# Hybrid attention and gated-recurrence layer with a Strassen-style feed-forward block

A Trainium2 kernel in Tile, and a series of changes to it. Each change is traced through the code, then its result is given.

The kernel runs one layer on 1,024 tokens of 1,024 channels: a norm, eight attention heads, four gated recurrent heads, an output projection, a second norm, a gated feed-forward block and a final norm. `Ring` streams weights through five raw slots, and each piece is split into F32R `hi` and `lo` tiles, so that a product becomes three matmuls. Generators interleave the work: `Fill` feeds projections between `score_steps` and `value_steps`, and a list of timed `steps` places the recurrence and `attn_norm`. PE is scheduled manually and keeps program order, while instructions of the other engines follow Tile's data dependencies, slot releases and the few `pin` calls. PSUM tags `mm`, `s`, `o` and `t` have two banks each in the first phase, and most `hg` tags have one slot.

## The inputs

The reference program's inputs, by name, type and shape:

~~~text
x: float32 [1, 1024, 1024]
norm1_g: float32 [1, 1024]
w_in: float32 [1, 1024, 3584]
attn_norm_g: float32 [1, 512]
hgrn_norm_g: float32 [1, 512]
hgrn_lb_logits: float32 [2, 512]
w_out: float32 [1, 1024, 1024]
norm2_g: float32 [1, 1024]
w_up: float32 [1, 1024, 5632]
conv_w: float32 [1, 3, 2816]
conv_b: float32 [1, 2816]
w_down: float32 [1, 2816, 1024]
final_norm_g: float32 [1024]
~~~

## The kernel

This version passes the check below. Parts that the changes do not touch are left out, as marked.

~~~python
import math
from contextlib import ExitStack
from itertools import islice
import concourse.bass as bass
import concourse.tile as tile
from concourse import mybir
from concourse._compat import with_exitstack
from concourse.masks import make_identity
F32 = mybir.dt.float32
F32R = mybir.dt.float32r
I32 = mybir.dt.int32
AF = mybir.ActivationFunctionType
ALU = mybir.AluOpType
PSUM = bass.MemoryType.PSUM
P = 128
SEQ = 1024
DM = 1024
NCT = DM // P
H2 = 512
NH = 8
DH = 64
NG = 4
NFF = 22
EPS = 1e-6
KS = 4
NPAIR = 10
BIG = 1e30
V_G1 = 0
V_AG = 8
V_HG = 12
V_LB = 16
V_G2 = 24
V_CW = 32
V_CB = V_CW + 3 * NFF
V_GF = V_CB + NFF
V_N = V_GF + 8
def f32(ap):
    return ap.bitcast(F32)
class Ring:
    def __init__(self, nc, pool, plan, tag="w", raws=5, depth=5, low=None):
        self.nc, self.pool, self.tag = nc, pool, tag
        self.RAWS, self.DEPTH, self.low = raws, depth, low or nc.gpsimd
        self.plan, self.at, self.live, self.n = list(plan), 0, {}, 0
        self.raws = 0
        self.aside = {}
        self.on_vector = ()
        self.order = self.pin = lambda ins: ins
        self.high = nc.scalar.copy
    def raw(self, src=None):
        t = self.pool.tile([P, H2], F32, tag=f"raw{self.tag}", name=f"raw{self.tag}{self.raws}", bufs=self.RAWS)
        self.raws += 1
        if src is not None:
            t = t[:, : src.shape[-1]]
            self.order(self.nc.sync.dma_start(t, src))
        return t
    def fill(self, count=99):
        while count and self.at < len(self.plan):
# ... lines 58 to 68 left out
            else:
                self.n += 1
                hi = self.pool.tile([P, H2], F32R, tag=f"{self.tag}hi", name=f"{self.tag}hi{i}", bufs=self.DEPTH)
                lo = self.pool.tile([P, H2], F32R, tag=f"{self.tag}lo", name=f"{self.tag}lo{i}", bufs=self.DEPTH)
# ... lines 73 to 75 left out
            self.live[key] = (hi, lo)
    def get(self, key):
        return self.live[key]
    def done(self, key):
        del self.live[key]
        self.n -= key not in self.aside
        self.fill()
class Mix:
    def __init__(self, nc, w):
        self.nc, self.w, self.g1 = nc, w, None
    def part(self, i):
        return self.w[:, H2 * i : H2 * (i + 1)]
    def a11(self, ring):
        self.g0, self.v0, self.v1 = (ring.raw(self.part(i)) for i in range(3))
        return self.g0
    def s1(self, ring):
        self.s = ring.raw()
        self.nc.vector.tensor_add(self.s, self.v0, self.v1)
        self.nc.vector.tensor_sub(self.v0, self.g0, self.v0)
        return self.s
    def s2(self, ring):
        self.nc.vector.tensor_sub(self.s, self.s, self.g0)
        return self.s
    def s3(self, ring):
        return self.v0
    def a12(self, ring):
        if self.g1 is None:
            self.g1 = ring.raw(self.part(3))
        return self.g1
    def s4(self, ring):
        self.nc.vector.tensor_sub(self.s, self.a12(ring), self.s)
        return self.s
    def a22(self, ring):
        return self.v1
class DownMix:
    def __init__(self, nc, pool, w, k, s, t, r, order):
        self.nc, self.pool, self.w, self.k, self.order = nc, pool, w, k, order
        self.s, self.t, self.r = s, t, r
    def load(self, f, i, t):
        self.order(self.nc.sync.dma_start(t, self.w[2 * self.k + f, :, i * H2 : (i + 1) * H2]))
        return t
    def a22(self, ring):
        self.s = self.load(1, 1, self.s)
        return self.s
    def s1(self, ring):
        self.load(0, 1, self.t)
        self.nc.vector.tensor_add(self.s, self.t, self.s)
        return self.s
    def a11(self, ring):
        self.load(0, 0, self.r)
        return self.r
    def s3(self, ring):
        self.nc.vector.tensor_sub(self.t, self.r, self.t)
        return self.t
    def s2(self, ring):
        self.nc.vector.tensor_sub(self.s, self.s, self.r)
        return self.s
    def a12(self, ring):
        self.load(1, 0, self.r)
        return self.r
    def s4(self, ring):
        self.nc.vector.tensor_sub(self.s, self.r, self.s)
        return self.s
class Fill:
    def __init__(self):
        self.q, self.credit = [], 0.0
    def add(self, *gens):
        self.q += gens
    def run(self, us=1e9):
        self.credit += us
        while self.q and self.credit > 0:
            c = next(self.q[0], None)
            if c is None:
                self.q.pop(0)
            else:
                self.credit -= c
        if us > 1e6:
            self.credit = 0.0
@with_exitstack
def hybrid_kernel(ctx: ExitStack, tc: tile.TileContext, xT, w_qk, w_tok, w_hg, w_out, w_up,
                  w_down, vecs, amask, hmask, out):
    nc = tc.nc
    PE, DVE, ACT, POOL = nc.tensor, nc.vector, nc.scalar, nc.gpsimd
    ctx.enter_context(tc.manual_schedule(engines={mybir.EngineType.PE}))
    def pool(name, side, **kw):
        return tc.tile_pool(name=name, bufs=1, side=side, reuse_waits="tile", **kw)
    cpool = ctx.enter_context(pool("const", "left"))
    ringp = ctx.enter_context(pool("ring", "left"))
    vec = cpool.tile([P, V_N], F32, name="vec")
    nc.scalar.dma_start(vec, vecs)
    ACT.preload_act_table_set("natural_log_exp_and_others")
    ones_r = cpool.tile([P, P], F32R, name="ones")
    ones = f32(ones_r)
    lb = cpool.tile([P, 96], F32, name="lb")
    epool = ctx.enter_context(pool("eps", "right"))
    eps_ = epool.tile([P, 120], F32, name="eps")
    epst = eps_[:, 0:1]
    rv_cm = pool("rv", "right")
    rv = rv_cm.__enter__()
    ident = rv.tile([P, P], F32, name="ident")
    R1T = rv.tile([P, P], F32, name="R1T")
    DVE.memset(ones, 1.0)
    DVE.memset(eps_, EPS)
    make_identity(nc, ident)
    halves = [slice(0, H2), slice(H2, SEQ)]
    plan = []
    def want(key, src):
        plan.append(((key, 0), src[:, 0:H2]))
        plan.append(((key, 1), src[:, H2 : 2 * H2]))
    def want_tok(key, g):
        for i in range(4):
            plan.append(((key, i), w_tok[g, i // 2, :, (i % 2) * H2 : (i % 2 + 1) * H2]))
    def want_iv(i):
        def piece(c):
            def load(ring):
                t = ring.raw()
                w = w_tok[2:4, c // 4, :, (c % 4) * 256 : (c % 4 + 1) * 256]
                ring.order(nc.sync.dma_start(t.rearrange("p (g n) -> p g n", g=2), w.rearrange("g p n -> p g n")))
                return t
            return load
        for c in range(NCT):
            plan.append(((("iv", i), c), piece(c)))
    def want_hg(kind, h):
        want((kind, h), w_hg[4 * {"hq": 0, "hf": 1, "hg": 2}[kind] + h])
# ... lines 200 to 214 left out
    HG = [(x, h, hf, hf == 1) for h in range(2) for x in ("hf", "hq", "hg") for hf in range(2)]
# ... lines 216 to 223 left out
    def out_order(hf, d):
        order = [(p, e) for p in range(2) for e in (d, d + 1)]
        return sorted(order, key=lambda x: x[1]) if (hf, d) == (0, 0) else order
    for hf in range(2):
        for d in range(0, NCT, 2):
            for part, e in out_order(hf, d):
                plan.append(((("out", hf, e), part), w_out[e, :, part * H2 : (part + 1) * H2]))
    def part(f, i):
        return w_up[f, :, H2 * i : H2 * (i + 1)]
    for f in range(NFF):
        if f < 2:
            plan += [((x, f), part(f, i)) for x, i in (("a11", 0), ("a12", 3), ("a21", 1), ("a22", 2))]
        else:
            m = Mix(nc, w_up[f])
            xs = ("a11", "a12", "s1", "s2", "s3", "s4", "a22") if f == 2 else ("a11", "s1", "s2", "s3", "a12", "s4", "a22")
            plan += [((x, f), getattr(m, x)) for x in xs]
    ring = Ring(nc, ringp, plan)
    ring.on_vector = [("qk", 0), ("qk", 1), "V0"]
    def col(j):
        return vec[:, j : j + 1]
    def rstd(y, ms, t, ss, inv):
        ACT.activation(t, ss, AF.Ln, bias=epst, scale=inv)
        ACT.activation(y, t, AF.Exp, scale=-0.5)
        DVE.tensor_scalar(ms, ss, inv, EPS, op0=ALU.mult, op1=ALU.add)
        DVE.tensor_mul(t, y, y)
        DVE.scalar_tensor_tensor(ms, t, -0.5, ms, op0=ALU.mult, op1=ALU.mult)
        DVE.scalar_tensor_tensor(y, ms, 1.5, y, op0=ALU.add, op1=ALU.mult)
        return y
    def rstd_part(y, t, ss, inv):
        ACT.activation(t, ss, AF.Ln, bias=epst, scale=inv)
        ACT.activation(y, t, AF.Exp, scale=-0.5)
        ACT.activation(t, y, AF.Square)
        DVE.scalar_tensor_tensor(t, ss, EPS / inv, t, op0=ALU.add, op1=ALU.mult)
        DVE.scalar_tensor_tensor(y, t, -3.0 / inv, y, op0=ALU.add, op1=ALU.mult)
        return y
    def parts_of(x, tile):
        hi, lo = tile("hi"), tile("lo")
        ACT.copy(hi, x)
        DVE.tensor_sub(lo, x, f32(hi))
        return hi, lo
    def sum_parts(ps, parts):
        for i, x in enumerate(parts):
            PE.matmul(ps, ones_r, x, start=(i == 0), stop=(i == len(parts) - 1))
    def rtile(name, dt=F32):
        return rv.tile([P, H2], dt, tag="r", name=name, bufs=8)
    def vtile(shape, dt, name):
        return rv.tile(shape, dt, tag="v", name=name, bufs=2)
    u_cm = pool("u", "left")
    up_ = u_cm.__enter__()
    uhi = up_.tile([P, NCT, SEQ], F32R, name="uhi")
    ulo = up_.tile([P, NCT, SEQ], F32R, name="ulo")
    R1 = up_.tile([P, SEQ], F32, name="R1")
    ps1_cm = pool("ps1", "left", space=PSUM)
    ps1 = ps1_cm.__enter__()
    def bank(tag, name):
        return ps1.tile([P, H2], F32, tag=tag, name=name, bufs=2)
    at_cm = pool("at", "right")
    at = at_cm.__enter__()
    TB = 3
    def aside(i):
        return tuple(at.tile([P, H2], F32R, tag=x, name=f"{x}w{i}", bufs=TB) for x in ("th", "tl"))
    ring.aside = {(("qk", 1), i): aside for i in range(2)}
    ring.aside["a12", 1] = None
    warm = bank("mm", "warm")
    def busy(n):
        for _ in range(n):
            PE.matmul(warm[:, :P], ones, ones, start=True, stop=True)
    busy(8)
    between = {(("qk", 0), 0, 0): (4, 1), (("qk", 0), 0, 1): (2, 0)}
    pin = tc.keep_in_program_order
    xts = {hf: vtile([P, NCT, H2], F32, f"xt{hf}") for hf in range(2)}
    def load_x(hf, c):
        pin(nc.sync.dma_start(xts[hf][:, c], xT[c, :, halves[hf]]))
    sums = {}
    def scale_x(hf, c):
        t = halves[hf]
        x = xts[hf][:, c]
        pin(ACT.mul(uhi[:, c, t], x, col(V_G1 + c)))
        pin(DVE.scalar_tensor_tensor(ulo[:, c, t], x, col(V_G1 + c), f32(uhi[:, c, t]), op0=ALU.mult, op1=ALU.subtract))
    squares = {}
    def square_x(hf, c, order=lambda ins: ins):
        sq = squares[hf, c] = rtile(f"sq{hf}_{c}")
        order(ACT.activation(sq, xts[hf][:, c], AF.Square))
    def sum_x(hf, c, order=lambda ins: ins):
        if c == 1:
            sums[hf] = squares[hf, 0]
        order(DVE.tensor_add(sums[hf], sums[hf], squares[hf, c]))
    def rms1(hf):
        ss = bank("t", f"ss{hf}")
        PE.matmul(ss, ones, sums[hf], start=True, stop=True)
        st = bank("t", f"sst{hf}")
        for i in range(4):
            PE.matmul(st[:, i : i + 1], sums[hf][:, i * P : (i + 1) * P], ones[:, 0:1], start=True, stop=True)
        rstd(R1[:, halves[hf]], rtile(f"ms{hf}"), rtile(f"rt{hf}"), ss, 1.0 / DM)
        tm = rv.tile([P, 64], F32, name=f"rst{hf}")
        rstd(R1T[:, 4 * hf : 4 * hf + 4], tm[:, 0:4], tm[:, 4:8], st[:, 0:4], 1.0 / DM)
    ring.order = ring.pin = pin
    load_x(0, 0)
    ring.high = DVE.tensor_copy
    ring.fill(1)
    ring.high = ACT.copy
    scale_x(0, 0)
    load_x(0, 1)
# ... lines 327 to 332 left out
    for c in range(4, NCT):
# ... lines 334 to 336 left out
        if c > 4:
            sum_x(0, c - 4, pin)
    for c in range(NCT):
        load_x(1, c)
        scale_x(1, c)
        if c < 4:
            square_x(0, 4 + c, pin)
            sum_x(0, 4 + c, pin)
    ring.order = ring.pin = lambda ins: ins
    for v, n, inv in ((V_AG, 4, 1.0 / 512), (V_HG, 4, 1.0 / P), (V_G2, 8, 1.0 / DM), (V_GF, 8, 1.0 / DM)):
        POOL.tensor_scalar(vec[:, v : v + n], vec[:, v : v + n], -0.5 * inv, 0.0, op0=ALU.mult, op1=ALU.add)
    def dense(key, hf, evac, last, tag="mm"):
        t = halves[hf]
        ps = bank(tag, f"p{key}{hf}".translate({ord(x): "_" for x in "(', )"}))
        for c in range(NCT):
            hi, lo = ring.get((key, c // 4))
            s = slice((c % 4) * P, (c % 4 + 1) * P)
            b = between.get((key, hf, c), (0, 0))
            PE.matmul(ps, hi[:, s], uhi[:, c, t], start=(c == 0), stop=False)
            busy(b[0])
            PE.matmul(ps, hi[:, s], ulo[:, c, t], start=False, stop=False)
            PE.matmul(ps, lo[:, s], uhi[:, c, t], start=False, stop=(c == NCT - 1))
            busy(b[1])
            if last and c % 4 == 3:
                ring.done((key, c // 4))
            yield 0.65
        evac(ps)
    def tok(key, t, evac, last, tag="mm"):
        ps = bank(tag, f"p{key}_{t}")
        tk = slice(t * P, (t + 1) * P)
        for c in range(NCT):
            hi, lo = ring.get((key, c // 2))
# ... lines 369 to 391 left out
    def tok_pair(i, evac, lag=2):
        ps = {}
        for k in range(NCT + lag):
            for e in range(2):
                c = k - e * lag
                if not 0 <= c < NCT:
                    continue
                if c == 0:
                    ps[e] = bank("mm", f"piv{i}_{e}")
                hi, lo = ring.get((("iv", i), c))
                tk = slice((2 * i + e) * P, (2 * i + e + 1) * P)
                PE.matmul(ps[e], uhi[:, c, tk], hi, start=(c == 0), stop=False)
                PE.matmul(ps[e], uhi[:, c, tk], lo, start=False, stop=False)
                PE.matmul(ps[e], ulo[:, c, tk], hi, start=False, stop=(c == NCT - 1))
                if e:
                    ring.done((("iv", i), c))
                yield 0.65
                if c == NCT - 1:
                    evac(2 * i + e, ps[e])
# ... lines 411 to 414 left out
    if True:
        mask = at.tile([P, SEQ], F32, name="mask")
        nc.sync.dma_start(mask, amask)
        NQ = 2
        kls = []
        for i in range(NQ):
            kl = at.tile([P, SEQ], F32R, name=f"kl{i}")
            POOL.memset(f32(kl[64:128]), 0.0)
            kls.append(kl)
        qk = {}
        def qk_half(h, hf, last, tag="mm"):
            t = halves[hf]
            def evac(ps):
                if hf == 0:
                    qk[h] = (at.tile([P, SEQ], F32R, tag="qs", name=f"qs{h}", bufs=NQ),
                             at.tile([P, SEQ], F32R, tag="kh", name=f"kh{h}", bufs=NQ), kls[h % NQ])
                qs, kh, kl = qk[h]
                x = at.tile([P, H2], F32, tag="x", name=f"x{h}_{hf}")
                DVE.tensor_mul(x, ps, R1[:, t])
                ACT.mul(qs[0:64, t], x[0:64], DH ** -0.5)
                ACT.copy(kh[64:128, t], x[64:128])
                DVE.tensor_copy(kh[0:64, t], x[64:128])
                DVE.scalar_tensor_tensor(qs[64:128, t], x[0:64], DH ** -0.5, f32(qs[0:64, t]),
                                         op0=ALU.mult, op1=ALU.subtract)
                DVE.tensor_sub(kl[0:64, t], x[64:128], f32(kh[64:128, t]))
            return dense(("qk", h), hf, evac, last, tag)
        def qk_block(h):
            return [qk_half(h, 0, False), qk_half(h, 1, True)]
        def v_evac(g):
            def evac(t, ps):
                if g not in vs:
                    vs[g] = vtile([P, 8, 4, P], F32R, f"v{g}")
                dst = vs[g][:, t]
                src = ps[:, :256].rearrange("p (h e) -> p h e", h=4)
                ACT.mul(dst[:, :, 0:64], src, R1T[:, t : t + 1])
                DVE.scalar_tensor_tensor(dst[:, :, 64:128], src, R1T[:, t : t + 1], f32(dst[:, :, 0:64]),
                                         op0=ALU.mult, op1=ALU.subtract)
            return evac
        def score_steps(h, j):
            Ps = []
            qs, kh, kl = qk[h]
            for i in range(2):
                qb = 2 * j + i
                n = (qb + 1) * P
                Pt = at.tile([P, (5 + i + 2 * (j % 2)) * P], F32, tag=f"P{j % 2}{i}", name=f"P{h}_{qb}")
                st = at.tile([P, 16], F32, tag="st", name=f"st{h}_{qb}", bufs=8)
                Ps.append(Pt)
                for k0 in range(0, n, H2):
                    w = min(n, k0 + H2) - k0
                    S = bank("s", f"S{h}_{qb}_{k0}")
                    q = qs[:, qb * P : (qb + 1) * P]
                    PE.matmul(S[:, :w], q, kh[:, k0 : k0 + w], start=True, stop=False)
                    PE.matmul(S[:, :w], q, kl[:, k0 : k0 + w], start=False, stop=True)
                    m = SEQ - n + k0
                    DVE.tensor_tensor_reduce(Pt[:, k0 : k0 + w], S[:, :w], mask[:, m : m + w], -1.0, BIG * 3,
                                             op0=ALU.add, op1=ALU.min, accum_out=st[:, k0 // H2 : k0 // H2 + 1])
                    if k0 + w == n:
                        if k0:
                            DVE.tensor_tensor(st[:, 0:1], st[:, 0:1], st[:, 1:2], op=ALU.min)
                        ACT.activation(Pt[:, :n], Pt[:, :n], AF.Exp, bias=st[:, 0:1], scale=-1.0, accum_out=st[:, 2:3])
                        DVE.reciprocal(st[:, 3:4], st[:, 2:3])
                        for s0 in range(0, n, H2):
                            e = Pt[:, s0 : min(n, s0 + H2)]
                            POOL.tensor_scalar(e, e, st[:, 3:4], 1.0, op0=ALU.mult, op1=ALU.mult)
                    yield Ps
        pending = []
        def value_steps(h, j, Ps):
            A, B = Ps
            O = bank("o", f"O{h}_{j}")
            V = vs[h // 4]
            parts = {}
            def tr(i):
                T = bank("t", f"T{h}_{j}_{i}")
                last = i == j
                k0, k1 = slice(2 * i * P, (2 * i + 1) * P), slice((2 * i + 1) * P, (2 * i + 2) * P)
                PE.transpose(T[:, 0:128], A[:, k0], ident)
                PE.transpose(T[:, 128:256], B[:, k0], ident)
                if not last:
                    PE.transpose(T[:, 256:384], A[:, k1], ident)
                    PE.transpose(T[:, 384:512], B[:, k1], ident)
                    n = 512
                else:
                    PE.transpose(T[:, 256:384], B[:, k1], ident)
                    n = 384
                th = at.tile([P, H2], F32R, tag="th", name=f"th{h}_{j}_{i}", bufs=TB)
                tl = at.tile([P, H2], F32R, tag="tl", name=f"tl{h}_{j}_{i}", bufs=TB)
                ACT.copy(th[:, :n], T[:, :n])
                DVE.tensor_sub(tl[:, :n], T[:, :n], f32(th[:, :n]))
                parts[i] = th, tl
            def pv(i):
                th, tl = parts.pop(i)
                last = i == j
                v0, v1 = V[:, 2 * i, h % 4, :], V[:, 2 * i + 1, h % 4, :]
                PE.matmul(O[:, 0:256], v0, th[:, 0:256], start=(i == 0), stop=False)
                PE.matmul(O[:, 0:256], v0, tl[:, 0:256], start=False, stop=False)
                o_, m_ = (O[:, 0:256], slice(256, 512)) if not last else (O[:, 128:256], slice(256, 384))
                PE.matmul(o_, v1, th[:, m_], start=False, stop=False)
                PE.matmul(o_, v1, tl[:, m_], start=False, stop=last)
            def end():
                ot = at.tile([64, 256], F32, tag="ot", name=f"ot{h}_{j}", bufs=2)
                ACT.copy(ot, O[64:128, 0:256])
                r0 = 64 * (h % 2)
                DVE.tensor_add(raw[h // 2, j // 2][r0 : r0 + 64, (j % 2) * 256 : (j % 2 + 1) * 256], O[0:64, 0:256], ot)
            for i in range(j + 1):
                tr(i)
                yield
                pending.append((pv, i, end if i == j else None))
                if len(pending) > 2:
                    late_pv()
                    yield
        def late_pv():
            pv, i, end = pending.pop(0)
            pv(i)
            if end:
                end()
        def iv_evac(t, ps):
            nonlocal iv
            if iv is None:
                iv = vtile([P, 8, 512], F32, "iv")
            ACT.mul(iv[:, t], ps, R1T[:, t : t + 1])
        lo4, hi4, all8 = range(4), range(4, 8), range(8)
        v0 = [tok("V0", t, v_evac(0), t == 7, "mm" if t > 1 else "s") for t in all8]
        pairs = [[qk_half(h, hf, hf == 1, "o" if hf else "mm") for h in range(2)] for hf in range(2)]
        for h in (0, 0, 1, 1):
# ... lines 539 to 550 left out
        for c in range(NCT):
            square_x(1, c)
            if c:
                sum_x(1, c)
        fill.add(*v0[:3])
        fill.run()
        ring.on_vector = [(x, h) for x in ("hf", "hq", "hg") for h in range(NG)]
        ring.on_vector += [(("out", 1, d), i) for d in range(NCT) for i in range(2)]
        for Ps in score_steps(0, 0):
            pass
        fill.add(v0[3])
        fill.run()
        rms1(1)
        for c in range(4):
            for hf in range(2):
                raw[c, hf] = rtile(f"raw_{c}_{hf}")
        fill.add(v0[4])
        fill.run()
        ivs = [tok_pair(i, iv_evac) for i in range(4)]
        beside = {
            0: v0[5:] + [two("V1", 0, v_evac(1))],
            1: qk_block(2) + [two("V1", 1, v_evac(1))],
            2: qk_block(3) + [two("V1", 2, v_evac(1))],
# ... lines 574 to 577 left out
            7: [ivs[2], ivs[3]],
        }
        cost = {h: 4.8 * (4 if h in (5, 6) else 3) for h in range(NH)}
        cost[NH - 1] = 12.8
        for h in range(NH):
            fill.add(*beside[h])
            for j in range(4):
                nxt = (h, j + 1) if j < 3 else (h + 1, 0)
                sc = score_steps(*nxt) if nxt[0] < NH else iter(())
                n_sc = 0 if nxt[0] == NH else (2 if nxt[1] < 2 else 4)
                va = value_steps(h, j, Ps)
                n_va = 2 * j + 2
                share = cost[h] / 4 / (n_sc + n_va)
                nPs = None
                k = 0
                if (h, j) == (NH - 1, 3):
                    fill.run(1.6)
                while True:
                    got = next(sc, None)
                    nPs = got or nPs
                    if got:
                        fill.run(share)
                    more = None
                    if not got or k % 2:
                        if h == 0 and k == 1 and j < 2:
                            next(pairs[1][j], None)
                        more = next(va, 0)
                        if more is None:
                            fill.run(share)
                    if not got and more == 0:
                        break
                    k += 1
                Ps = nPs
            fill.run()
        while pending:
            late_pv()
    at_cm.__exit__(None, None, None)
    mix_cm = pool("mix", "right")
    mix = mix_cm.__enter__()
    attn_lo = mix.tile([P, 4, SEQ], F32R, name="attn_lo")
    rec_hi0 = mix.tile([P, 4, H2], F32R, name="rec_hi0")
    def gtile(name, dt=F32):
        return mix.tile([P, H2], dt, tag="g", name=name, bufs=4)
# ... lines 621 to 623 left out
    with pool("hg", "right") as hg:
        hm = hg.tile([P, P], I32, name="hm")
        nc.sync.dma_start(hm, hmask)
        def ht(tag, nm, bufs=1):
            return hg.tile([P, H2], F32, tag=tag, name=nm, bufs=bufs)
        def sigmoid(dst, src):
            ACT.activation(dst, src, AF.Exp, scale=-1.0)
            ACT.activation(dst, dst, AF.Ln, bias=1.0)
            ACT.activation(dst, dst, AF.Exp, scale=-1.0)
        gate = {}
        def f_half(h, hf, last):
            def evac(ps):
                nm = f"{h}_{hf}"
                A, B = ht("A", "A" + nm, 2), ht("B", "B" + nm, 2)
# ... lines 638 to 645 left out
        def q_half(h, hf, last):
            def evac(ps):
                nm = f"{h}_{hf}"
                E, F = ht("E", "E" + nm, 2), ht("F", "F" + nm)
                DVE.tensor_mul(E, ps, R1[:, halves[hf]])
                DVE.tensor_scalar_max(F, E, -40.0)
                sigmoid(F, F)
                DVE.tensor_mul(E, E, F)
                gate[h, hf].append(E)
            return dense(("hq", h), hf, evac, last)
        G = {}
        def g_half(h, hf, last):
            def evac(ps):
                nm = f"{h}_{hf}"
                g_, F = gtile("G" + nm) if h < 2 else rtile("G" + nm), ht("F", "Fg" + nm)
                DVE.tensor_mul(g_, ps, R1[:, halves[hf]])
                DVE.tensor_scalar_max(F, g_, -40.0)
                sigmoid(F, F)
                POOL.tensor_mul(g_, g_, F)
                G[h, hf] = g_
            return dense(("hg", h), hf, evac, last)
        def attn_norm(hf):
            t = halves[hf]
            acc, s2 = gtile(f"asq{hf}"), gtile(f"asq{hf}_s")
            ACT.activation(acc, raw[0, hf], AF.Square)
            for c in range(1, 4):
                ACT.activation(s2, raw[c, hf], AF.Square)
                DVE.tensor_add(acc, acc, s2)
            yield
            ss = bank("t", f"ass{hf}")
            PE.matmul(ss, ones, acc, start=True, stop=True)
            R = rstd_part(acc, s2, ss, 1.0 / 512)
            yield
            for c in range(4):
                if c == 2:
                    yield
                a = raw[c, hf]
                DVE.scalar_tensor_tensor(a, a, col(V_AG + c), R, op0=ALU.mult, op1=ALU.mult)
                ACT.copy(attn_hi[:, c, t], a)
                DVE.tensor_sub(attn_lo[:, c, t], a, f32(attn_hi[:, c, t]))
            yield
        lg = vec[:, V_LB : V_LB + 2 * NG]
        tm = hg.tile([P, NG], F32, name="lb_m")
        e01 = hg.tile([P, 2 * NG], F32, name="lb_e")
# ... lines 690 to 698 left out
        AT = hg.tile([P, 4, P], F32, name="AT")
        POOL.memset(AT, 0.0)
        state = {}
        def recur(h, hf):
            A, B, E = gate.pop((h, hf))
            nm = f"{h}_{hf}"
            C = ht("C", "C" + nm)
# ... lines 706 to 709 left out
            sm = hg.tile([P, 12], F32, tag="sm", name=f"sm{nm}", bufs=2)
# ... lines 711 to 713 left out
            ex = hg.tile([P, 12], F32, tag="ex", name=f"ex{nm}", bufs=2)
# ... lines 715 to 735 left out
            DVE.copy_predicated(AT, hm.unsqueeze(1).to_broadcast([P, 4, P]), pA3)
            yield
            psU = bank("s", f"psU{nm}")
            n = 3 if hf else 4
            for c in range(n):
                s = slice(c * P, (c + 1) * P)
                PE.matmul(psU[:, s], kT[:, s], iv[:, 4 * hf + c, h * P : (h + 1) * P], start=True, stop=True)
            U = ht("rs_m", f"U{nm}").rearrange("p (c t) -> p c t", c=4)
            DVE.tensor_mul(U[:, :n], psU[:, : n * P].rearrange("p (c v) -> p c v", c=n),
                           ex[:, 8 : 8 + n].unsqueeze(2).to_broadcast([P, n, P]))
            st = ht("rs_y", f"st{nm}").rearrange("p (c t) -> p c t", c=4)
            if hf:
                DVE.scalar_tensor_tensor(U[:, 0], state[h], ex[:, 4:5], U[:, 0], op0=ALU.mult, op1=ALU.add)
                DVE.tensor_scalar_mul(st[:, 0], state[h], ex[:, 0:1])
            for c in range(1, 4):
                if c < n:
                    DVE.scalar_tensor_tensor(U[:, c], U[:, c - 1], ex[:, 4 + c : 5 + c], U[:, c], op0=ALU.mult, op1=ALU.add)
                DVE.tensor_scalar_mul(st[:, c], U[:, c - 1], ex[:, c : c + 1])
            if hf == 0:
                state[h] = hg.tile([P, P], F32, tag="carry", name=f"carry{h}", bufs=2)
                POOL.tensor_copy(state[h], U[:, 3])
            yield
            psO = bank("o", f"psO{nm}")
            for c in range(4):
                s = slice(c * P, (c + 1) * P)
                no_state = hf == 0 and c == 0
                PE.matmul(psO[:, s], AT[:, c], iv[:, 4 * hf + c, h * P : (h + 1) * P], start=True, stop=no_state)
                if not no_state:
                    PE.matmul(psO[:, s], E[:, s], st[:, c], start=False, stop=True)
            sq, ss = ht("rs_m", f"hsq{nm}"), hg.tile([P, 12], F32, tag="sm", name=f"hss{nm}", bufs=2)
            for c in range(4):
                s = slice(c * P, (c + 1) * P)
                ACT.activation(sq[:, s], psO[:, s], AF.Square, accum_out=ss[:, c : c + 1])
            R = rstd_part(ss[:, 4:8], ss[:, 8:12], ss[:, 0:4], 1.0 / P)
            on = ht("rs_y", f"on{nm}")
            DVE.tensor_mul(on.rearrange("p (c v) -> p c v", c=4), psO.rearrange("p (c v) -> p c v", c=4),
                           R.unsqueeze(2).to_broadcast([P, 4, P]))
            yield
            psT = bank("t", f"psT{nm}")
            for c in range(4):
                s = slice(c * P, (c + 1) * P)
                PE.transpose(psT[:, s], on[:, s], ident)
            g_ = G[h, hf]
            DVE.scalar_tensor_tensor(g_, psT, col(V_HG + h), g_, op0=ALU.mult, op1=ALU.mult)
            yield
            yield
        def split_rec(hf):
            if hf == 1:
                rec_hi[1] = vtile([P, 4, H2], F32R, "rec_hi1")
            for h in range(NG):
                g_ = G.pop((h, hf))
                rec_lo[h, hf] = (gtile if hf else rtile)(f"rl{h}_{hf}", F32R)
                ACT.copy(rec_hi[hf][:, h], g_)
                DVE.tensor_sub(rec_lo[h, hf], g_, f32(rec_hi[hf][:, h]))
        def weave(chain, us, n, other=None, skip=0):
            for i, _ in enumerate(chain):
                fill.run(us / n)
                if other and i >= skip:
                    next(other, None)
            fill.run()
# ... lines 796 to 798 left out
        steps = []
        def rec_steps(h, hf):
            chain = iter(())
            def first():
                nonlocal chain
                chain = recur(h, hf)
                next(chain)
            yield first
            while True:
                yield lambda: next(chain, None)
        for n, (h, hf) in enumerate(((0, 0), (0, 1), (1, 0), (1, 1), (2, 0), (3, 0), (2, 1), (3, 1))):
            at = 4.5 + 3 * n + 0.5 * (n in (0, 7))
            start = at - 1.1 if n == 7 else place["hq", h, hf]
            steps += zip((start, at, at + 1, at + 2.2, at + 3.7), rec_steps(h, hf))
        for hf in range(2):
            norm = attn_norm(hf)
            steps += [(6.75 * hf + x, lambda norm=norm: next(norm, None)) for x in (0.25, 2.25, 3.25, 4.25)]
        steps.sort(key=lambda x: x[0])
        done = 0
        fill.run(0.1)
        def play(end):
            nonlocal done
            while steps and steps[0][0] < end:
                at, f = steps.pop(0)
                fill.run(5.2 * (at - done))
                done = at
                f()
            fill.run(5.2 * (end - done))
            done = end
# ... lines 828 to 832 left out
        h_ = hp.tile([P, NCT, SEQ], F32, name="h")
        op_cm = pool("op", "left")
        op = op_cm.__enter__()
        def otile(tag, name, bufs, dt=F32):
            return op.tile([P, H2], dt, tag=tag, name=name, bufs=bufs)
# ... lines 838 to 881 left out
    def norm2(hf):
# ... lines 883 to 888 left out
        else:
            y, tt = (n2p.tile([P, H2], F32, name=f"r2{x}_0") for x in "yt")
        R = rstd_part(y, tt, ss, 1.0 / DM)
        for c in range(NCT):
            if hf:
                uf = uf1[c] = atile(f"uf2_1_{c}")
            else:
                uf = n2p.tile([P, H2], F32, tag="uf", name=f"uf2_0_{c}", bufs=2)
# ... lines 897 to 901 left out
    def operand(hf, n, tag):
        hi = u2p[hf].tile([P, n, H2], F32R, tag=tag + "h", name=f"{tag}h{hf}")
        lo = u2p[hf].tile([P, n, H2], F32R, tag=tag + "l", name=f"{tag}l{hf}")
        return [(hi[:, c], lo[:, c]) for c in range(n)]
# ... lines 906 to 917 left out
    T = {x: operand(1, KS, f"T{x}") for x in (1, 2, 3)}
    OPS = ("B11", "B21", "B22", "T1", "T2", "T3", "T4")
    dram_cm = tc.tile_pool(name="acts", bufs=1, space=bass.MemoryType.DRAM)
    dram = dram_cm.__enter__()
    spill = {(x, k): dram.tile([P, H2], F32, name=f"sp{x}_{k}") for k in range(NPAIR) for x in OPS}
    spill |= {(f, hf): dram.tile([P, H2], F32, name=f"sp_{f}_{hf}") for f in range(2) for hf in range(2)}
# ... lines 924 to 926 left out
    def atile(name, dt=F32):
        return ff.tile([P, H2], dt, tag="a", name=name, bufs=10)
# ... lines 929 to 931 left out
    def prod(ps, key, rhs, start, stop, last):
        hi, lo = ring.get(key)
        for n, (bhi, blo) in enumerate(rhs):
            s = slice(n * P, (n + 1) * P)
            PE.matmul(ps, hi[:, s], bhi, start=(start and n == 0), stop=False)
            PE.matmul(ps, hi[:, s], blo, start=False, stop=False)
            PE.matmul(ps, lo[:, s], bhi, start=False, stop=(stop and n == len(rhs) - 1))
        if last:
            ring.done(key)
    def plain(f, which, hf, last, ps):
        for i, x in enumerate(("a11", "a12") if which == "g" else ("a21", "a22")):
            prod(ps, (x, f), u2[hf][i * KS : (i + 1) * KS], i == 0, i == 1, last)
    gates, acts = {}, {}
    def out_dma(key, x, order=lambda ins: ins):
        order(nc.scalar.dma_start(spill[key], x))
    def conv(f, hf, g, src, val, order=lambda ins: ins):
        gates[hf] = g
        cv = otile("cv", f"cv{f}_{hf}", 2)
        order(ACT.activation(cv, src, AF.Identity, bias=col(V_CB + f), scale=col(V_CW + 2 * NFF + f)))
        def tap(j, dst, x):
            DVE.scalar_tensor_tensor(dst, x, col(V_CW + j * NFF + f), dst, op0=ALU.mult, op1=ALU.add)
# ... lines 953 to 960 left out
        if f < 2:
            out_dma((f, hf), a)
    def pair_sums(k, order=lambda ins: ins):
        fa, fb = 2 * k + 2, 2 * k + 3
        a11, a12, a21, a22 = (acts.pop(x) for x in ((fa, 0), (fa, 1), (fb, 0), (fb, 1)))
# ... lines 966 to 972 left out
    def gate(f, hf, pg):
        g = otile("g", f"g{f}_{hf}", 2)
        ACT.copy(g, pg)
        return g
    def plain_conv(f, hf, g, pv):
        conv(f, hf, g, g, lambda: pv)
    def split(pair, x):
        ACT.copy(pair[0], x)
        DVE.tensor_sub(pair[1], x, f32(pair[0]))
# ... lines 982 to 992 left out
    def sum_4(c):
        x12, x22 = uf1[c], uf1[KS + c]
        hi, lo = b21[c]
        DVE.tensor_sub(x12, f32(hi), x22)
        DVE.tensor_add(x12, x12, f32(lo))
# ... lines 998 to 1016 left out
    for hf in range(2):
        sum_123(2 + hf)
        p1["v", hf] = bank("t", f"p1v{hf}")
        plain(1, "v", hf, hf == 1, p1["v", hf])
        plain_conv(1, hf, g1[hf], p1["v", hf])
    T[4] = operand(1, KS, "b12")
    def last_sums():
        for c in range(KS):
            sum_4(c)
            split(T[4][c], uf1[c])
            yield
    ps1_cm.__exit__(None, None, None)
    with pool("ps2", "left", space=PSUM) as ps2:
        def bank2(name):
            return ps2.tile([P, H2], F32, tag="u", name=name, bufs=8)
        def up(f, sums):
            terms = {1: ("a11", b11), 2: ("a12", b21), 3: ("s4", b22), 4: ("a22", T[4]), 5: ("s1", T[1]),
                     6: ("s2", T[2]), 7: ("s3", T[3])}
            ps = {}
            u, v, w = otile("q", f"u{f}", 1), otile("g", f"v{f}", 2), otile("w", f"w{f}", 1)
            g0 = otile("g", f"g{f}", 2)
            for i in (1, 2, 5, 6, 7, 3, 4) if f == 2 else (1, 5, 6, 7, 2, 3, 4):
# ... lines 1039 to 1054 left out
                elif i == 3:
                    DVE.tensor_add(v, ps[3], v)
            def end(order=lambda ins: ins):
                def val0():
                    order(DVE.tensor_add(u, ps[4], u))
                    return u
                conv(f, 0, g0, g0, val0, order)
                conv(f, 1, v, v, lambda: w, order)
# ... lines 1063 to 1076 left out
        X_ = dx.tile([P, 6, H2], F32, name="x")
        W01 = dx.tile([P, 8, H2], F32R, name="w01")
        STAGES = (("a22", "T4"), ("s1", "T1"), ("a11", "B11"), ("s3", "T3"), ("s2", "T2"), ("a12", "B21"),
                  ("s4", "B22"))
        r21, r11 = ([dw.tile([P, H2], F32, tag=x, name=f"{x}_{n}", bufs=NPAIR) for n in range(NPAIR)] for x in ("r21", "r11"))
        r22 = [dw.tile([P, H2], F32, tag="r22", name=f"r22_{n}", bufs=NPAIR) for n in range(NPAIR)]
# ... lines 1083 to 1105 left out
        X = [None] * KS
        late = []
        def h_at(i, j, d):
            return h_[:, KS * i + d, halves[j]]
        def add(i, j, d, x):
            DVE.tensor_add(h_at(i, j, d), x, h_at(i, j, d))
        def down_block(d, t, name):
# ... lines 1113 to 1126 left out
        def final(k):
# ... lines 1128 to 1133 left out
            else:
                sum_parts(ss[:, :w], facc[k])
            R, tt = (ttile(x, f"rf{x}_{k}", 2) for x in "yt")
            rstd_part(R[:, :w], tt[:, :w], ss[:, :w], 1.0 / DM)
            yield
            for d in range(NCT):
                DVE.scalar_tensor_tensor(h_[:, d, t], h_[:, d, t], col(V_GF + d), R[:, :w], op0=ALU.mult, op1=ALU.mult)
                if d % 2:
                    nc.sync.dma_start(out[d - 1 : d + 1, :, t].rearrange("d p t -> p d t"), h_[:, d - 1 : d + 1, t])
                yield
        def down_piece(k, tail):
            t = pieces[k]
            w = t.stop - t.start
            facc[k] = [None] * 4
            for d in range(NCT):
                down_block(d, t, f"pdl{k}_{d}")
                i = d - 4 if d >= 6 and k == 2 else d % 2
                if facc[k][i] is None:
                    facc[k][i] = ttile(f"acc{i}", f"facc{k}_{i}", 2)[:, :w]
                    ACT.activation(facc[k][i], h_[:, d, t], AF.Square)
                else:
                    sq = ttile("sq", f"sqf{k}_{d}", 4)[:, :w]
                    ACT.activation(sq, h_[:, d, t], AF.Square)
                    (POOL if k == 2 and d < 6 else DVE).tensor_add(facc[k][i], facc[k][i], sq)
                if d >= 4:
                    next(tail, None)
            if k < 2:
                DVE.tensor_add(facc[k][0], facc[k][0], facc[k][1])
                facc[k] = parts_of(facc[k][0], lambda x: ttile("sq", f"facc{x}{k}", 4, F32R)[:, :w])
            for _ in tail:
                pass
        for x, y in STAGES:
            last = x == "s4"
# ... lines 1167 to 1169 left out
                def ttile(tag, name, bufs, dt=F32):
                    return otile(tags[tag][0], name, tags[tag][1], dt)
# ... lines 1172 to 1206 left out
        def ttile(tag, name, bufs, dt=F32):
            return tp.tile([P, H2], dt, tag=tag, name=name, bufs=bufs)
# ... lines 1209 to 1219 left out
_ARGS = ["xT", "w_qk", "w_tok", "w_hg", "w_out", "w_up", "w_down", "vecs", "amask", "hmask"]
# ... lines 1221 to 1226 left out
    def blocks(w, n):
        return c(w.reshape(8, P, n, P).transpose(2, 1, 0, 3)).reshape(n, P, 1024)
# ... lines 1229 to 1247 left out
def kernel(**inputs):
# ... lines 1249 to 1256 left out
    for name in _ARGS:
        v = lay[name]
        arrays[f"in_{name}_dram"] = v
        args.append(nc.dram_tensor(f"in_{name}_dram", v.shape, _mybir.dt.from_np(v.dtype), kind="ExternalInput").ap())
    args.append(nc.dram_tensor("out_0_dram", (8, P, SEQ), F32, kind="ExternalOutput").ap())
# ... lines 1262 to 1267 left out
~~~

## The check

Each version is built for the chip and then run in the instruction-level simulator with its race detector on. The run must end, and the outputs must be finite and agree with the reference within bounds. A version can fail by a data race (a PSUM bank conflict among them), a semaphore race, a deadlock, NaN or inf, wrong values, a read of memory that it has not written, or a refusal by the build. The simulator fills memory that was never written with NaN and refuses most reads of bytes that still belong to an earlier tile. Tile gives a tile its slot at its first write; tiles of one tag take their slots in the order in which the code first writes them, while other ready work may be reordered; a deadlock over slots is found when the kernel is built.

## Change 1, to the kernel above

~~~diff
--- before.py
+++ after.py
@@ -522,11 +522,15 @@
                 if len(pending) > 2:
                     late_pv()
                     yield
+        ends = []
         def late_pv():
             pv, i, end = pending.pop(0)
             pv(i)
             if end:
-                end()
+                ends.append(end)
+        def late_ends():
+            while ends:
+                ends.pop(0)()
         def iv_evac(t, ps):
             nonlocal iv
             if iv is None:
@@ -595,6 +599,7 @@
                 while True:
                     got = next(sc, None)
                     nPs = got or nPs
+                    late_ends()
                     if got:
                         fill.run(share)
                     more = None
@@ -611,6 +616,7 @@
             fill.run()
         while pending:
             late_pv()
+        late_ends()
     at_cm.__exit__(None, None, None)
     mix_cm = pool("mix", "right")
     mix = mix_cm.__enter__()
@@ -671,9 +677,10 @@
             for c in range(1, 4):
                 ACT.activation(s2, raw[c, hf], AF.Square)
                 DVE.tensor_add(acc, acc, s2)
+            parts = parts_of(acc, lambda x: hg.tile([P, H2], F32R, tag={"hi": "kT", "lo": "rs_y"}[x], name=f"asq{x}{hf}"))
             yield
             ss = bank("t", f"ass{hf}")
-            PE.matmul(ss, ones, acc, start=True, stop=True)
+            sum_parts(ss, parts)
             R = rstd_part(acc, s2, ss, 1.0 / 512)
             yield
             for c in range(4):
@@ -1024,7 +1031,8 @@
         for c in range(KS):
             sum_4(c)
             split(T[4][c], uf1[c])
-            yield
+            if c % 2:
+                yield
     ps1_cm.__exit__(None, None, None)
     with pool("ps2", "left", space=PSUM) as ps2:
         def bank2(name):
~~~

This change defers each head block's `end()` through an `ends` list run by `late_ends()`, sums `attn_norm`'s squares from split parts held under tags `kT` and `rs_y`, and yields less often in `last_sums`. Two things are to be checked: whether each `O` bank is read before tag `o` needs its slot again, and whether the `kT` and `rs_y` slots free in an order PE's program order permits.

`bank` gives tag `o` two slots. `value_steps` yields after every `late_pv()`, and the next trip calls `late_ends()` before `next(va, 0)`, so `ends` holds at most one entry and both reads of that `O` are issued before another `pv`. The closing `late_ends()` takes the last one. The `O` banks are read in time.

Pool `hg` gives `kT` and `rs_y` one slot each. `attn_norm(1)` is played at 7.0, 9.0, 10.0 and 11.0. At 7.0 `parts_of` puts `asqhi1` in `kT` and `asqlo1` in `rs_y`; their last reader, `sum_parts(ss, parts)`, comes at 9.0.

Chain (0, 0) has `at` = 5.0, and `recur` also yields once in the lines left out: `on0_0` needs `rs_y` at 7.2, and its `psT` transposes follow at 8.7. So `on0_0` waits for `asqlo1`, `asqlo1` for the matmuls of 9.0, those matmuls for the transposes ahead of them in PE's program order, and the transposes for `on0_0`. Chain (0, 1), with `at` = 7.5, closes a second circle: its `kT` tile waits for `asqhi1`, and the `psU` matmuls of 8.5 read that tile before 9.0.

Verdict: it deadlocks.

Result: the version deadlocked.

~~~text
DeadlockException: Deadlock detected!
Tile kT0_1_4245 (needed by I-4246, InstTensorCopy from kernel.py::741) is waiting for a slot of tag 'kT' of pool 'hg' (bufs=1); all of that tag's slots are held by asqhi1_4188.
Tile on0_0_4214 (needed by I-4215, InstTensorTensor from kernel.py::778) is waiting for a slot of tag 'rs_y' of pool 'hg' (bufs=1); all of that tag's slots are held by asqlo1_4189.
Tile whi81_4364 (needed by I-4366, InstTensorCopy from kernel.py::73) is waiting for a slot of tag 'whi' of pool 'ring' (bufs=5); all of that tag's slots are held by whi76_3996, whi77_4095, whi78_4113, whi79_4224, whi80_4259.
Tile raww86_4613 (needed by I-4614, InstDMACopy from kernel.py::54) is waiting for a slot of tag 'raww' of pool 'ring' (bufs=5); all of that tag's slots are held by raww81_4362, raww82_4402, raww83_4513, raww84_4547, raww85_4574.
[cut]
~~~

## Change 2, to the kernel above

~~~diff
--- before.py
+++ after.py
@@ -169,13 +169,14 @@
     lb = cpool.tile([P, 96], F32, name="lb")
     epool = ctx.enter_context(pool("eps", "right"))
     eps_ = epool.tile([P, 120], F32, name="eps")
-    epst = eps_[:, 0:1]
+    epst, onehalf = eps_[:, 0:1], eps_[:, 64:65]
     rv_cm = pool("rv", "right")
     rv = rv_cm.__enter__()
     ident = rv.tile([P, P], F32, name="ident")
     R1T = rv.tile([P, P], F32, name="R1T")
     DVE.memset(ones, 1.0)
-    DVE.memset(eps_, EPS)
+    DVE.memset(eps_[:, 0:64], EPS)
+    DVE.memset(eps_[:, 64:120], 1.5)
     make_identity(nc, ident)
     halves = [slice(0, H2), slice(H2, SEQ)]
     plan = []
@@ -241,13 +242,13 @@
     ring.on_vector = [("qk", 0), ("qk", 1), "V0"]
     def col(j):
         return vec[:, j : j + 1]
-    def rstd(y, ms, t, ss, inv):
+    def rstd(y, t, ss, inv):
         ACT.activation(t, ss, AF.Ln, bias=epst, scale=inv)
         ACT.activation(y, t, AF.Exp, scale=-0.5)
-        DVE.tensor_scalar(ms, ss, inv, EPS, op0=ALU.mult, op1=ALU.add)
-        DVE.tensor_mul(t, y, y)
-        DVE.scalar_tensor_tensor(ms, t, -0.5, ms, op0=ALU.mult, op1=ALU.mult)
-        DVE.scalar_tensor_tensor(y, ms, 1.5, y, op0=ALU.add, op1=ALU.mult)
+        ACT.activation(t, y, AF.Square)
+        DVE.scalar_tensor_tensor(t, ss, EPS / inv, t, op0=ALU.add, op1=ALU.mult)
+        ACT.activation(t, t, AF.Identity, bias=onehalf, scale=-0.5 * inv)
+        DVE.tensor_mul(y, t, y)
         return y
     def rstd_part(y, t, ss, inv):
         ACT.activation(t, ss, AF.Ln, bias=epst, scale=inv)
@@ -314,9 +315,9 @@
         st = bank("t", f"sst{hf}")
         for i in range(4):
             PE.matmul(st[:, i : i + 1], sums[hf][:, i * P : (i + 1) * P], ones[:, 0:1], start=True, stop=True)
-        rstd(R1[:, halves[hf]], rtile(f"ms{hf}"), rtile(f"rt{hf}"), ss, 1.0 / DM)
+        rstd(R1[:, halves[hf]], rtile(f"rt{hf}"), ss, 1.0 / DM)
         tm = rv.tile([P, 64], F32, name=f"rst{hf}")
-        rstd(R1T[:, 4 * hf : 4 * hf + 4], tm[:, 0:4], tm[:, 4:8], st[:, 0:4], 1.0 / DM)
+        rstd(R1T[:, 4 * hf : 4 * hf + 4], tm[:, 0:4], st[:, 0:4], 1.0 / DM)
     ring.order = ring.pin = pin
     load_x(0, 0)
     ring.high = DVE.tensor_copy
@@ -343,20 +344,15 @@
             square_x(0, 4 + c, pin)
             sum_x(0, 4 + c, pin)
     ring.order = ring.pin = lambda ins: ins
-    for v, n, inv in ((V_AG, 4, 1.0 / 512), (V_HG, 4, 1.0 / P), (V_G2, 8, 1.0 / DM), (V_GF, 8, 1.0 / DM)):
-        POOL.tensor_scalar(vec[:, v : v + n], vec[:, v : v + n], -0.5 * inv, 0.0, op0=ALU.mult, op1=ALU.add)
     def dense(key, hf, evac, last, tag="mm"):
         t = halves[hf]
         ps = bank(tag, f"p{key}{hf}".translate({ord(x): "_" for x in "(', )"}))
         for c in range(NCT):
             hi, lo = ring.get((key, c // 4))
             s = slice((c % 4) * P, (c % 4 + 1) * P)
-            b = between.get((key, hf, c), (0, 0))
             PE.matmul(ps, hi[:, s], uhi[:, c, t], start=(c == 0), stop=False)
-            busy(b[0])
             PE.matmul(ps, hi[:, s], ulo[:, c, t], start=False, stop=False)
             PE.matmul(ps, lo[:, s], uhi[:, c, t], start=False, stop=(c == NCT - 1))
-            busy(b[1])
             if last and c % 4 == 3:
                 ring.done((key, c // 4))
             yield 0.65
@@ -514,7 +510,7 @@
                 ot = at.tile([64, 256], F32, tag="ot", name=f"ot{h}_{j}", bufs=2)
                 ACT.copy(ot, O[64:128, 0:256])
                 r0 = 64 * (h % 2)
-                DVE.tensor_add(raw[h // 2, j // 2][r0 : r0 + 64, (j % 2) * 256 : (j % 2 + 1) * 256], O[0:64, 0:256], ot)
+                pin(DVE.tensor_add(raw[h // 2, j // 2][r0 : r0 + 64, (j % 2) * 256 : (j % 2 + 1) * 256], O[0:64, 0:256], ot))
             for i in range(j + 1):
                 tr(i)
                 yield
@@ -522,11 +518,15 @@
                 if len(pending) > 2:
                     late_pv()
                     yield
+        ends = []
         def late_pv():
             pv, i, end = pending.pop(0)
             pv(i)
             if end:
-                end()
+                ends.append(end)
+        def late_ends():
+            while ends:
+                ends.pop(0)()
         def iv_evac(t, ps):
             nonlocal iv
             if iv is None:
@@ -595,6 +595,7 @@
                 while True:
                     got = next(sc, None)
                     nPs = got or nPs
+                    late_ends()
                     if got:
                         fill.run(share)
                     more = None
@@ -611,6 +612,7 @@
             fill.run()
         while pending:
             late_pv()
+        late_ends()
     at_cm.__exit__(None, None, None)
     mix_cm = pool("mix", "right")
     mix = mix_cm.__enter__()
@@ -1023,8 +1025,11 @@
     def last_sums():
         for c in range(KS):
             sum_4(c)
+            if c % 2:
+                yield
+        for c in range(KS):
             split(T[4][c], uf1[c])
-            yield
+        yield
     ps1_cm.__exit__(None, None, None)
     with pool("ps2", "left", space=PSUM) as ps2:
         def bank2(name):
@@ -1138,8 +1143,11 @@
             yield
             for d in range(NCT):
                 DVE.scalar_tensor_tensor(h_[:, d, t], h_[:, d, t], col(V_GF + d), R[:, :w], op0=ALU.mult, op1=ALU.mult)
-                if d % 2:
-                    nc.sync.dma_start(out[d - 1 : d + 1, :, t].rearrange("d p t -> p d t"), h_[:, d - 1 : d + 1, t])
+                if k == 2 and d >= 6:
+                    (nc.sync if d % 2 else nc.scalar).dma_start(out[d, :, t], h_[:, d, t])
+                elif d % 2:
+                    q = nc.scalar if k == 2 and d == 3 else nc.sync
+                    q.dma_start(out[d - 1 : d + 1, :, t].rearrange("d p t -> p d t"), h_[:, d - 1 : d + 1, t])
                 yield
         def down_piece(k, tail):
             t = pieces[k]
@@ -1154,7 +1162,7 @@
                 else:
                     sq = ttile("sq", f"sqf{k}_{d}", 4)[:, :w]
                     ACT.activation(sq, h_[:, d, t], AF.Square)
-                    (POOL if k == 2 and d < 6 else DVE).tensor_add(facc[k][i], facc[k][i], sq)
+                    (POOL if k == 2 and d % 2 == 0 else DVE).tensor_add(facc[k][i], facc[k][i], sq)
                 if d >= 4:
                     next(tail, None)
             if k < 2:
~~~

This change rewrites `rstd` with `onehalf`, drops the POOL scaling of `vec` and `dense`'s `busy` calls, defers `end()`, and reorders `last_sums` and the final adds and stores. Two things are to be checked: whether every result of `rstd_part` still meets a gain carrying its `-0.5 * inv` factor, and whether every `T[4]` split is issued before the product that reads it.

With m = inv·ss + EPS, `rstd_part` forms t = m·y²/inv and returns (t − 3/inv)·y. The Newton step is −0.5·(m·y² − 3)·y, so the returned value is the true factor times −2/inv. The new `rstd` applies `-0.5 * inv` and `onehalf` itself, so `R1` and `R1T` are right.

The deleted `POOL.tensor_scalar` loop was what multiplied the gains at `V_AG`, `V_HG`, `V_G2` and `V_GF` by `-0.5 * inv`. `vec` now keeps what `nc.scalar.dma_start(vec, vecs)` loaded, yet `attn_norm`, `norm2` and `final` still call `rstd_part`, with 1/512, 1/DM and 1/DM. `attn_norm` therefore scales by −1024, and `final` multiplies `h_` by `col(V_GF + d)` and an `R` that is −2048 times too large, then stores it to `out`.

In the kernel above the fourth split comes on the fourth resume of `last_sums`, and the `a22` product reads all of `T[4]`, so at least four resumes precede it. The new generator issues all four splits on its third. That place holds; the uncancelled factor makes the output wrong.

Verdict: it gives wrong values.

Result: the version gave wrong values.

~~~text
output 0 (1, 1024, 1024): relative error 2.049e+03 (under 2e-2 is asked for); farthest at (0, 170, 795): -30437.150390625 for 8.994873046875
~~~

## Change 3, to the kernel above

~~~diff
--- before.py
+++ after.py
@@ -235,7 +235,7 @@
             plan += [((x, f), part(f, i)) for x, i in (("a11", 0), ("a12", 3), ("a21", 1), ("a22", 2))]
         else:
             m = Mix(nc, w_up[f])
-            xs = ("a11", "a12", "s1", "s2", "s3", "s4", "a22") if f == 2 else ("a11", "s1", "s2", "s3", "a12", "s4", "a22")
+            xs = ("a11", "a12", "s1", "s2", "s3", "a22", "s4") if f == 2 else ("a11", "s1", "s2", "s3", "a12", "s4", "a22")
             plan += [((x, f), getattr(m, x)) for x in xs]
     ring = Ring(nc, ringp, plan)
     ring.on_vector = [("qk", 0), ("qk", 1), "V0"]
@@ -285,11 +285,8 @@
     ring.aside = {(("qk", 1), i): aside for i in range(2)}
     ring.aside["a12", 1] = None
     warm = bank("mm", "warm")
-    def busy(n):
-        for _ in range(n):
-            PE.matmul(warm[:, :P], ones, ones, start=True, stop=True)
-    busy(8)
-    between = {(("qk", 0), 0, 0): (4, 1), (("qk", 0), 0, 1): (2, 0)}
+    for _ in range(8):
+        PE.matmul(warm[:, :P], ones, ones, start=True, stop=True)
     pin = tc.keep_in_program_order
     xts = {hf: vtile([P, NCT, H2], F32, f"xt{hf}") for hf in range(2)}
     def load_x(hf, c):
@@ -351,12 +348,9 @@
         for c in range(NCT):
             hi, lo = ring.get((key, c // 4))
             s = slice((c % 4) * P, (c % 4 + 1) * P)
-            b = between.get((key, hf, c), (0, 0))
             PE.matmul(ps, hi[:, s], uhi[:, c, t], start=(c == 0), stop=False)
-            busy(b[0])
             PE.matmul(ps, hi[:, s], ulo[:, c, t], start=False, stop=False)
             PE.matmul(ps, lo[:, s], uhi[:, c, t], start=False, stop=(c == NCT - 1))
-            busy(b[1])
             if last and c % 4 == 3:
                 ring.done((key, c // 4))
             yield 0.65
~~~

This change swaps `a22` and `s4` in the ring plan for `f == 2` and replaces `busy` and `between` with eight plain warm-up matmuls. Two things are to be checked: whether `s4` and `a22` are both live with the right raw contents when `up(2)` gets them, within `RAWS` and `DEPTH`, and whether nothing else needs `busy`, `between` or later writes to `warm`.

For `f == 2`, `Mix` takes five raw tiles, exactly `RAWS`: `g0`, `v0`, `v1` in `a11`, `g1` in `a12`, `s` in `s1`. `a22` only returns `v1`, and `s4` writes only `s`, from `g1` and `s`, so both entries have the same contents in either order. The next block's raws follow the last readers of these slots, all of which are earlier plan entries.

`up(2)` takes `a11`, `a12`, `s1`, `s2`, `s3`, `s4`, `a22`. With `DEPTH` five, the sixth pair, now `a22`, follows `a11` into its slots, and the seventh, `s4`, follows `a12`. PE reads `a11` and `a12` first, and each `done` calls `fill()`, so `s4` is live at its turn.

Every `busy` matmul wrote `ones` times `ones` to `warm[:, :P]`, and the eight kept ones leave the same values there. The definition of `between`, its lookup and both calls in `dense` go together. The three matmuls into `ps` keep their `start` and `stop`, and `warm` has its own bank, so the sums are unchanged.

Verdict: it passes the check.

Result: the version passed the check.

## Change 4, to the kernel above

~~~diff
--- before.py
+++ after.py
@@ -554,16 +554,18 @@
                 sum_x(1, c)
         fill.add(*v0[:3])
         fill.run()
+        rms1(1)
+        for g in pairs[1]:
+            next(g, None)
         ring.on_vector = [(x, h) for x in ("hf", "hq", "hg") for h in range(NG)]
         ring.on_vector += [(("out", 1, d), i) for d in range(NCT) for i in range(2)]
-        for Ps in score_steps(0, 0):
-            pass
-        fill.add(v0[3])
-        fill.run()
-        rms1(1)
         for c in range(4):
             for hf in range(2):
                 raw[c, hf] = rtile(f"raw_{c}_{hf}")
+        fill.add(v0[3])
+        fill.run()
+        for Ps in score_steps(0, 0):
+            pass
         fill.add(v0[4])
         fill.run()
         ivs = [tok_pair(i, iv_evac) for i in range(4)]
@@ -578,7 +580,6 @@
             7: [ivs[2], ivs[3]],
         }
         cost = {h: 4.8 * (4 if h in (5, 6) else 3) for h in range(NH)}
-        cost[NH - 1] = 12.8
         for h in range(NH):
             fill.add(*beside[h])
             for j in range(4):
~~~

This change moves `rms1(1)`, the last step of `pairs[1]` and the `raw` allocation ahead of `v0[3]` and `score_steps(0, 0)`, and drops the last head's special cost. Two things are to be checked: whether each `pairs[1]` generator has only its evacuation left, with `R1`'s second half issued before it, and whether the `r`, `t` and `s` slots still free in the new order.

`evac` in `qk_half` reads `R1[:, t]`, and `rms1(1)` writes the half that `pairs[1]` needs. In the kernel above those evacuations therefore follow `rms1(1)`, where the loop resumes each generator once. `dense` yields eight times and calls `evac(ps)` on the ninth resume, so each stands at its eighth yield. The diff gives that resume right after `rms1(1)`, whose `sums[1]` the `square_x(1, c)` loop has completed. The lines it jumps over advance `v0`, `V1`, scores and values, so `qk[0]` and `qk[1]` already exist. The old `next(pairs[1][j], None)` now returns None.

`raw` tiles take `r` slots at their first write in `end()`, not at `rtile`. `v0[3]` uses `mm`, and `score_steps(0, 0)` uses `s`, `st`, `P00` and `P01`. So tag `r` keeps the order squares, `rms1` tiles, `raw`; tag `t` keeps `ss1`, `sst1`, then `T`; tag `s` keeps `v0[0]`, `v0[1]`, then `S`. Both `o` banks free before `O0_0`. The last head's `cost` becomes 14.4, which only spreads work that `fill.run()` drains.

Verdict: it passes the check.

Result: the version passed the check.

## Change 5, to the kernel above

~~~diff
--- before.py
+++ after.py
@@ -522,11 +522,15 @@
                 if len(pending) > 2:
                     late_pv()
                     yield
+        ends = []
         def late_pv():
             pv, i, end = pending.pop(0)
             pv(i)
             if end:
-                end()
+                ends.append(end)
+        def late_ends():
+            while ends:
+                ends.pop(0)()
         def iv_evac(t, ps):
             nonlocal iv
             if iv is None:
@@ -599,8 +603,6 @@
                         fill.run(share)
                     more = None
                     if not got or k % 2:
-                        if h == 0 and k == 1 and j < 2:
-                            next(pairs[1][j], None)
                         more = next(va, 0)
                         if more is None:
                             fill.run(share)
@@ -1024,7 +1026,8 @@
         for c in range(KS):
             sum_4(c)
             split(T[4][c], uf1[c])
-            yield
+            if c % 2:
+                yield
     ps1_cm.__exit__(None, None, None)
     with pool("ps2", "left", space=PSUM) as ps2:
         def bank2(name):
~~~

This change makes `late_pv` append `end` to `ends`, defines `late_ends`, removes the in-loop `next(pairs[1][j], None)`, and halves the yields in `last_sums`. Two things are to be checked: whether every `end` in `ends` is called so that `raw` is written before `attn_norm` reads it, and whether both `pairs[1]` generators still reach their evacuation into `qs`, `kh` and `kl` before `score_steps` reads those halves.

`late_pv` now appends to `ends`, and the diff defines `late_ends` without calling it. None of the 32 `end` bodies runs, so the `DVE.tensor_add` into `raw` is never issued and `attn_norm` would square unwritten tiles. That fault lies behind the whole head loop.

The evacuation of `pairs[1][0]` fills `qs0[:, 512:1024]` and reads `R1[:, halves[1]]`, which `rms1(1)` writes. It therefore cannot have run before `rms1(1)`, and the kernel above performs it by `next(pairs[1][j], None)` in trip h = 0, j = 0. With that line deleted, the generator stays at its eighth yield, short of `evac(ps)`.

Trip h = 0, j = 1 builds `score_steps(0, 2)`. Its first block has `qb` = 4, so `q = qs[:, qb * P : (qb + 1) * P]` is columns 512 to 639 of `qs0`, and `PE.matmul(S[:, :w], q, kh[:, k0 : k0 + w], start=True, stop=False)` reads them. The first-half evacuation wrote only columns 0 to 511. This read of unwritten memory comes in head 0, long before the missing `raw` is read.

Verdict: it reads memory that it has not written, or goes out of bounds.

Result: the version read memory that it had not written, or went out of bounds.

~~~text
RuntimeError: Attempt to read data for sbuf tensor qs0_310 (id: 43) accessed memory that's uninitialized
~~~
